# A change to a kernel

A Trainium2 kernel in raw Bass. Each change is traced through the code before it is run; then its result is given, and at the end why.

## The inputs

From the reference program:

~~~python
D_MODEL = 1024
BATCH = 1
SEQ = 256
DEPTH = 1
RET_HEADS = 4
RET_DK = 128
RET_DV = 256
RET_CHUNK = 128
ROPE_BASE = 10000.0
ATT_PATTERNS = ((128, 1), (512, 4), (2048, 16))
ATT_GROUPS = 3
ATT_HEADS_PER_GROUP = 4
ATT_HEADS = ATT_GROUPS * ATT_HEADS_PER_GROUP
ATT_DH = 128
ATT_QBLOCK = 128
REL_BUCKETS = 32
REL_MAX_EXACT = REL_BUCKETS // 2
REL_MAX_DIST = 2048
N_EXPERTS = 32
TOP_K = 4
D_EXPERT = D_MODEL
SWIGLU_LIMIT = 7.0
SWIGLU_ALPHA = 1.702
MOE_BLOCK = 128
EPS = 1e-6
GN_EPS = 1e-5
RET_QK_W = RET_HEADS * RET_DK
RET_V_W = RET_HEADS * RET_DV
ATT_W = ATT_HEADS * ATT_DH
ATT_OUT_W = ATT_HEADS_PER_GROUP * ATT_DH
IN_SPLITS = (RET_QK_W, RET_QK_W, RET_V_W, RET_V_W, ATT_W, ATT_W, ATT_W, D_MODEL, D_MODEL)
IN_W = 9728
DEPTH_2 = 2
N_MIXERS = 2
HEAD_DIM = 64
N_MIX_HEADS = 12
W_MIX = N_MIX_HEADS * HEAD_DIM
N_MEM_HEADS = 4
W_MEM = N_MEM_HEADS * HEAD_DIM
N_MEM = 256
GMLP_CHUNK = 128
MOBA_BLOCK = 256
MOBA_TOPK = 3
MOBA_Q_BLOCK = 64
LN_EPS = 1e-5
def setup_inputs(seed=0):
    out = dict(first_inputs(seed))
    for name, value in second_inputs(seed + 1).items():
        if name != "x":
            out[name + "_2"] = value
    return out
def setup_inputs(seed=0):
    import zlib
    import numpy as np
    out = dict(_drawn_inputs(seed))
    spreads = {}
    factors = {'g_mix': 4.208,
     'rel_bias': 5.609,
     'g_ffn': 3.565,
     'b_router': 5.51,
     'b_mlp1': 8.0,
     'b_mlp2': 45.157,
     'g_final': 2.715,
     'a_ln_v_g_2': 89.906,
     'a_ln_v_b_2': 91.574,
     'a_b_s_2': 8.948,
     'mem_2': 2.758,
     'w_mem_kv_2': 2.694}
    for name, (base, spread) in spreads.items():
        noise = np.random.default_rng([zlib.crc32(name.encode()), seed]).standard_normal(out[name].shape)
        drawn = base * np.exp(spread * noise) if base else spread * noise
        out[name] = __import__('jax').numpy.asarray(drawn.astype(out[name].dtype))
    for name, factor in factors.items():
        out[name] = (out[name] * factor).astype(out[name].dtype)
    return out
~~~

## The kernel

This version passes the check below. Parts that the changes do not touch are left out, as marked.

~~~python
import math
from contextlib import ExitStack
import numpy as np
import concourse.bass as bass
from concourse import mybir
FP32 = mybir.dt.float32
F32R = mybir.dt.float32r
I32 = mybir.dt.int32
ALU = mybir.AluOpType
ACT = mybir.ActivationFunctionType
AX = mybir.AxisListType
P = 128
S = 256
T = S // P
D = 1024
KC = D // P
N = 512
# ... lines 18 to 22 left out
E = 32
# ... lines 24 to 28 left out
HEADS, DH = 12, 64
# ... lines 30 to 36 left out
BANKS = 8
WIDE = 256
UNIT = SLOT // 2
BUFFERS = 4
# ... lines 41 to 69 left out
    half = RDK // 2
# ... lines 71 to 90 left out
class Job:
    def __init__(self, name, by, slots, units):
        self.name, self.by, self.slots, self.units = name, by, slots, units
        self.twin_before = None
        self.index = self.bank = self.freed = self.before = self.hi = None
        self.apart, self.ahead = False, 1
class Jobs:
    def __init__(self, banks):
        self.banks, self.turn = list(banks), 0
        self.list, self.by_name, self.counts, self.last_in = [], {}, {"act": 0, "dve": 0}, {}
        self.jobs = self.highs = self.parts = self.taken = 0
        self.slots, self.units, self.released, self.raw_released = [], [], {}, {}
# ... lines 103 to 113 left out
        for part in range(parts):
# ... lines 115 to 118 left out
    def rows(self, w, col, n=N):
        per = SLOT // n
        total = w.shape[0] // P
        return [self._slot("rows", w[P * k:P * min(k + per, total), col:col + n].rearrange("(k p) n -> p k n", p=P)) for k in range(0, total, per)]
# ... lines 123 to 126 left out
    def add(self, name, by, slots=(), bank=None, high=False, twin=False):
        job = Job(name, by, list(slots), [u for q in slots for u in self.slots[q][2]])
        job.index = self.jobs
        self.jobs += 1
        if bank is None:
            if twin:
                self.turn += self.turn % 2
            bank = self.banks[self.turn % len(self.banks)]
            self.turn += 2 if twin else 1
        job.bank, job.before = bank, self.last_in.get(bank)
# ... lines 137 to 141 left out
        job.freed = self.counts[by]
        if high:
            self.highs += 1
            job.hi = self.highs
        self.list.append(job)
        self.by_name[name] = job
        self._release(job)
        return job
    def pair(self, name, by, slots, apart=False, ahead=1):
        for t in range(T):
            job = self.add(f"{name}t{t}", by, slots)
            job.apart, job.ahead = apart, ahead
    def piece(self, name, by, slots):
        job = Job(name, by, list(slots), [])
# ... lines 156 to 162 left out
        job.freed = self.taken
# ... lines 164 to 178 left out
    def full(self, name):
        return self.by_name[name].index + 1
    def sequence(self):
        passed, later = 0, []
        head = [n for n, job in enumerate(self.list) if (job.name == self.opens if self.opens else 0 in job.units)][0]
# ... lines 184 to 187 left out
        raw = [n for n, job in enumerate(self.list[:head]) if job.slots]
# ... lines 189 to 191 left out
        for n, job in enumerate(self.list):
# ... lines 193 to 197 left out
            if n == head:
                for u in range(2, BUFFERS):
                    yield from split(u)
            before, after = job.units, []
            if job.apart:
                shared = len(job.units) - BUFFERS
                if job.name[-1] == "0":
                    before = job.units[:shared]
                else:
                    before, after = job.units[shared:shared + job.ahead], job.units[shared + job.ahead:]
            for u in (*later, *before) if job.units else before:
                if u == passed:
                    passed += 1
                    if u + BUFFERS < len(self.units):
                        yield from split(u + BUFFERS)
# ... lines 213 to 216 left out
class Stream:
    def __init__(self, nc, sem, jobs, ring, ring_slots, high, low, here=(), aside=()):
        self.aside, self.aside_here = list(aside), sem("aside_here") if aside else None
        self.nc, self.jobs, self.ring, self.ring_slots, self.high, self.low = nc, jobs, ring, ring_slots, high, low
        self.full, self.part, self.taken = sem("full"), sem("part_done"), sem("slot_taken")
# ... lines 222 to 224 left out
        self.hi_ready, self.lo_ready = sem("hi_ready"), sem("lo_ready")
# ... lines 226 to 228 left out
    def wait_freed(self, eng, name):
        job = self.jobs.by_name[name]
        eng.wait_ge(self.freed[job.by], job.freed)
# ... lines 232 to 246 left out
    def load(self, sp, q):
        kind, src, _ = self.jobs.slots[q]
        if self.aside_of(q) is None and q >= self.ring_slots:
# ... lines 250 to 253 left out
            else:
                sp.wait_ge(self.lo_ready, self.jobs.slots[old][2][-1] + 1)
        k, n = src.shape[1], src.shape[2]
        sp.dma_start(self.slot(q)[:, 0:k * n].rearrange("p (k n) -> p k n", n=n), src).then_inc(self.here_of(q)[0], 16)
    def views(self, u):
        q, part, chunks, n = self.jobs.units[u]
        if self.jobs.slots[q][0] == "wide":
            raw = self.slot(q).rearrange("p (k n) -> p k n", k=KC)[:, :, P * part:P * part + P]
            return raw, *(b[:, u % BUFFERS, :].rearrange("p (k n) -> p k n", k=KC) for b in (self.high, self.low))
        raw = self.slot(q)[:, UNIT * part:UNIT * part + chunks * n]
        return raw, self.high[:, u % BUFFERS, 0:chunks * n], self.low[:, u % BUFFERS, 0:chunks * n]
    def split_high(self, act, u):
        raw, hi, _ = self.views(u)
        self.wait_here(act, self.jobs.units[u][0])
        if u >= BUFFERS:
            self.wait_tensor(act, self.jobs.released[u - BUFFERS])
        self.nc.scalar.copy(hi, raw).then_inc(self.hi_ready, 1)
    def split_low(self, dve, u):
        raw, hi, lo = self.views(u)
        dve.wait_ge(self.hi_ready, u + 1)
        self.nc.vector.tensor_tensor(lo, raw, hi.bitcast(FP32), ALU.subtract).then_inc(self.lo_ready, 1)
    def start(self, pe, job):
        if job.before is not None:
            pe.wait_ge(self.freed[job.before.by], job.before.freed)
        if job.twin_before is not None:
            pe.wait_ge(self.freed[job.twin_before.by], job.twin_before.freed)
    def natural(self, pe, jobs, outs, xh, xl, ready=None, part=slice(None), opened=0, only=None, second_tile=None):
        units = jobs[0].units
        total = sum(self.jobs.units[u][2] for u in units)
        shared = len(units) - BUFFERS if jobs[0].apart else len(units)
# ... lines 284 to 288 left out
        for u, tiles, final in passes:
            _, _, chunks, n = self.jobs.units[u]
            pe.wait_ge(self.lo_ready, u + 1)
# ... lines 292 to 296 left out
            for c in range(chunks):
                if u == units[0] and only is not None and c == only:
                    return
                if u == units[0] and c < opened:
                    k += 1
                    continue
                hi, lo = (b[:, u % BUFFERS, n * c:n * c + n] for b in (self.high, self.low))
                for t in tiles:
                    s = slice(P * t, P * t + P)
                    self.nc.tensor.matmul(outs[t], xh[:, k, s], hi, start=k == 0, stop=False)
                    self.nc.tensor.matmul(outs[t], xh[:, k, s], lo, start=False, stop=False)
                    last = self.nc.tensor.matmul(outs[t], xl[:, k, s], hi, start=False, stop=k == total - 1)
# ... lines 309 to 313 left out
    def transposed(self, pe, job, bank, xh, xl, opened=0, only=None):
        for a, u in enumerate(job.units):
            pe.wait_ge(self.lo_ready, u + 1)
            for k in range(opened if a == 0 else 0, KC):
                if only is not None and k == only:
                    return
                out = bank[:, S * a:S * a + S]
                hi, lo = (b[:, u % BUFFERS, P * k:P * k + P] for b in (self.high, self.low))
                self.nc.tensor.matmul(out, hi, xh[:, k, :], start=k == 0, stop=False)
# ... lines 323 to 328 stand in the diff
            for k in range(KC):
                hi, lo = (b[:, u % BUFFERS, P * k:P * k + P] for b in (self.high, self.low))
                out = banks[:, N * a:N * a + N]
                if k:
                    self.nc.tensor.matmul(out[:, 0:S], lo, both[:, k, 0], start=False, stop=False)
                last = self.nc.tensor.matmul(out, hi, both[:, k].rearrange("p h s -> p (h s)"), start=k == 0, stop=k == KC - 1)
                if k == 0:
                    self.nc.tensor.matmul(out[:, 0:S], lo, both[:, k, 0], start=False, stop=False)
# ... lines 337 to 359 left out
def keep_busy(nc, M, bank, n):
    common = M["common"]
    for _ in range(n):
        nc.tensor.matmul(bank[:, 0:2 * P], common[:, 0:P], common[:, 0:2 * P], start=True, stop=True)
# ... lines 364 to 374 left out
def mixer(nc, M, A, scratch):
    x_sb, bank, small = M["x"], M["bank"], M["small"]
# ... lines 377 to 385 left out
    M = dict(M, mixer=ctx.enter_context(nc.sbuf_tensor("mixer_consts", [P, TABLE_W["mixer"]], FP32)))
    ring = ctx.enter_context(nc.sbuf_tensor("mixer_ring", [P, RING_MIX * SLOT], FP32))
    high = ctx.enter_context(nc.sbuf_tensor("mixer_w_hi", [P, BUFFERS, UNIT], F32R))
    low = ctx.enter_context(nc.sbuf_tensor("mixer_w_lo", [P, BUFFERS, UNIT], F32R))
# ... lines 390 to 428 left out
    jobs = Jobs(range(BANKS - 1))
# ... lines 430 to 446 left out
        for half in range(2):
# ... lines 448 to 453 left out
    def column(g, k):
        job = jobs.by_name["col1" if g else "col0a" if k < 4 else "col0b"]
        n = k if g else k % 4
        return job, bank[job.bank][:, n:n + 1]
    for name, col in (("rq", 0), ("rk", 512), ("rv0", 1024), ("rv1", 1536)):
        jobs.pair(name, "dve" if name in ("rq", "rk") else "act", jobs.rows(w_in, col))
# ... lines 460 to 463 left out
    for n in range(2):
        jobs.pair(f"rg{n}", "act", jobs.rows(w_in, 2048 + N * n))
        some_ada()
    units = [(h, t) for h in range(RH) for t in range(T)]
# ... lines 468 to 478 left out
    for g in range(AG - 1):
        jobs.pair(f"av{g}", "act", jobs.rows(w_in, 6144 + N * g))
        if g == 0:
            for n in range(4):
                jobs.add(f"retT{n}", "dve", high=True)
# ... lines 484 to 489 left out
    for u in range(len(units) + 1):
# ... lines 491 to 496 left out
        if filler and u < len(units):
            divided_at[len(jobs.units) + BUFFERS] = u
            for _ in range(2 if u == 1 else 1):
                name, by, w, col = filler.pop(0)
                jobs.pair(name, by, jobs.rows(w, col, WIDE if name[:2] == "gb" else N))
# ... lines 502 to 504 left out
        if u:
            jobs.add(f"ao{u - 1}", "dve", high=True)
        some_ada()
    assert not filler and not ada_left
    for half in range(2):
        jobs.pair(f"to{half}", "dve", jobs.rows(A["w_att_o"][0], N * half), apart=half == 1, ahead=2)
    for t in range(T):
        for half in range(2):
            jobs.add(f"mT{t}{half}", "dve", high=True)
# ... lines 514 to 518 left out
    for half in range(2):
        jobs.pair(f"wo{half}", "dve", jobs.rows(A["w_o"][0], N * half), apart=True, ahead=3)
    with ctx:
        def sem(name):
            return M["semaphore"]("mix_" + name)
        stream = Stream(nc, sem, jobs, [(ring, SLOT * n) for n in range(RING_MIX)], RING_MIX, high, low, aside=[(base, 0), (base, SLOT)])
        full, freed_by_act, freed_by_dve = stream.full, stream.freed["act"], stream.freed["dve"]
# ... lines 526 to 535 left out
        def high_places(job, b, parts=None):
# ... lines 537 to 544 left out
        def on_sync(sp):
# ... lines 546 to 555 left out
            sp.wait_ge(full, jobs.full("ao7"))
            for k in range(AHEAD):
                up_load(sp, M, A, 0, k)
        def on_gpsimd(pool):
# ... lines 560 to 569 left out
            pool.wait_ge(full, jobs.full("ao7"))
# ... lines 571 to 580 left out
        def on_scalar(act):
# ... lines 582 to 587 left out
            for what, job in jobs.sequence():
# ... lines 589 to 600 left out
                if job.by != "act":
                    if name in ("col0a", "col0b"):
                        act.wait_ge(freed_by_act, jobs.by_name["nT11"].freed)
# ... lines 604 to 673 left out
        def on_vector(dve):
# ... lines 675 to 688 left out
            def divide(u):
# ... lines 690 to 693 left out
                pr = probs[:, u % 2, :, 0:w]
                nc.vector.tensor_scalar(pr, pr, rsum[:, u % 2:u % 2 + 1], None, ALU.mult).then_inc(probs_ready, 1)
            def take(job):
# ... lines 697 to 699 left out
                for k in range(2):
                    rows, c = slab[:, D * k:D * k + D], cs[:, 2 * j + k:2 * j + k + 1]
# ... lines 702 to 720 left out
            for what, job in jobs.sequence():
# ... lines 722 to 734 left out
                if job.hi:
                    dve.wait_ge(full, job.index + 1)
                    dve.wait_ge(xh_ready, job.hi)
# ... lines 738 to 742 left out
                if job.by != "dve":
                    if name[:2] == "ga":
                        half, t = int(name[2]), int(name[4])
                        cols = slice(N * half, N * half + N)
                        wait_freed(dve, f"ro{half}t{t}")
                        wait_freed(dve, name)
                        nc.vector.scalar_tensor_tensor(m1[:, t, cols], sig[:, t, cols], 1.0, m1[:, t, cols], ALU.add, ALU.mult).then_inc(ga_applied, 1)
# ... lines 750 to 773 left out
                if name in ("col0a", "col0b"):
# ... lines 775 to 780 left out
                    for k in [*part, None]:
                        if k is not None:
                            nc.vector.tensor_scalar(hT[:, k, :], nT[:, k, :], scale[:, k:k + 1], shift[:, k:k + 1], ALU.mult, ALU.add).then_inc(h_value, 1)
                        low = part[-1] if k is None else k - 1
                        if low >= part[0]:
                            dve.wait_ge(h_value, low + 1)
                            dve.wait_ge(hx_high, low + 1)
                            nc.vector.tensor_tensor(xl[:, low, :], hT[:, low, :], xh[:, low, :].bitcast(FP32), ALU.subtract).then_inc(hx_low, 1)
# ... lines 789 to 804 left out
                if name[:2] in ("rq", "rk"):
# ... lines 806 to 815 left out
                    lo, hi = rot[:, t, i, :, 0:64], rot[:, t, i, :, 64:128]
# ... lines 817 to 823 left out
                    nc.vector.tensor_tensor(hi, hi, rtmp[:, 1], ALU.add).then_inc(rot_ready, 1)
# ... lines 825 to 855 left out
                cols = slice(N * half, N * half + N)
                dve.wait_ge(full, job.index + 1)
                if name.startswith("to"):
                    wait_freed(dve, f"gb{2 * half + 1}t{t}")
                    nc.vector.scalar_tensor_tensor(sig[:, t, cols], sig[:, t, cols], 1.0, b, ALU.add, ALU.mult).then_inc(freed_by_dve, 1)
                    dve.wait_ge(freed_by_dve, job.freed)
                    dve.wait_ge(ga_applied, 2 * T)
                    nc.vector.scalar_tensor_tensor(m1[:, t, cols], sig[:, t, cols], 0.5, m1[:, t, cols], ALU.mult, ALU.add).then_inc(merged_ready, 1)
                elif name.startswith("wo"):
# ... lines 865 to 869 left out
                    nc.vector.tensor_tensor(moved[:, t, :], b, rows_mod[:, 0, cols], ALU.mult).then_inc(freed_by_dve, 1)
                    dve.wait_ge(freed_by_dve, job.freed)
                    nc.vector.tensor_tensor(x_sb[:, t, cols], x_sb[:, t, cols], moved[:, t, :], ALU.add).then_inc(x_ready, 1)
# ... lines 873 to 875 left out
        def on_tensor(pe):
# ... lines 877 to 883 left out
            short = {"pT70": 1, "ao7": 1, "to0t0": 1}
            for job in jobs.list:
# ... lines 886 to 1019 left out
                else:
# ... lines 1021 to 1028 left out
                    elif name.startswith("to"):
                        wait_freed(pe, "ao7")
# ... lines 1031 to 1061 left out
def experts(nc, M, A, mixed):
    x_sb, psum, bank, small = M["x"], M["psum"], M["bank"], M["small"]
    ctx = ExitStack()
    ring = ctx.enter_context(nc.sbuf_tensor("expert_ring", [P, RING * SLOT - AHEAD * WIDE_SLOT], FP32))
    M = dict(M, expert_ring=ring)
    arena = ctx.enter_context(nc.sbuf_tensor("expert_arena", [P, 8928], FP32))
# ... lines 1068 to 1087 left out
    gates = free(arena, 8320, T, E)
# ... lines 1089 to 1094 left out
    ident, ones, before = const(M, "ident"), const(M, "ones"), const(M, "before")
    halves, rows32 = const(M, "halves"), const(M, "rows32")
    numbers = const(M, "slots", ROUNDS, P)
    U, BA, BT, BY, BG = psum[:, 4 * N:6 * N], 4, 5, 6, 7
    PAIRS = E // 2
    jobs = Jobs([n for n in range(BANKS - 1) if n != mixed["last_bank"]])
    for t in range(T):
        for half in range(2):
# ... lines 1103 to 1106 left out
    with ctx:
        def sem(name):
            return M["semaphore"]("moe_" + name)
        full, freed_by_act, freed_by_dve = sem("full"), sem("freed_by_act"), sem("freed_by_dve")
# ... lines 1111 to 1123 left out
        def wait_freed(eng, name):
            job = jobs.by_name[name]
            eng.wait_ge(freed[job.by], job.freed)
# ... lines 1127 to 1142 left out
        def on_sync(sp):
# ... lines 1144 to 1149 left out
            def down_load(i, e, k, odd, free_first):
# ... lines 1151 to 1156 left out
                if k == 0:
                    sp.dma_start(M["ahead"][:, :].rearrange("p (k n) -> p k n", k=4), src).then_inc(odd_here[0], 16)
# ... lines 1159 to 1167 left out
            def raw_free(n):
                sp.wait_ge(mixed["lo_ready"], max(mixed["raw_split"][0:n]))
# ... lines 1170 to 1218 left out
        def on_scalar(act):
# ... lines 1220 to 1222 left out
            for t in range(T):
# ... lines 1224 to 1227 left out
                for half in range(2 if t == 0 else 0):
                    act.wait_ge(full, jobs.full(f"hT{t}{half}"))
                    nc.scalar.copy(actT[:, 4 * half:4 * half + 4, P * t:P * t + P], bank[jobs.by_name[f"hT{t}{half}"].bank].rearrange("p (k s) -> p k s", k=4)).then_inc(freed_by_act, 1)
# ... lines 1231 to 1277 left out
        def on_vector(dve):
            step = Chain(dve, step_sem)
            for half in range(2):
                dve.wait_ge(full, jobs.full(f"hT1{half}"))
                nc.vector.tensor_copy(actT[:, 4 * half:4 * half + 4, P:2 * P], bank[jobs.by_name[f"hT1{half}"].bank].rearrange("p (k s) -> p k s", k=4)).then_inc(freed_by_dve, 1)
# ... lines 1283 to 1289 left out
            for t in range(T):
                dve.wait_ge(full, jobs.full(f"lg{t}"))
                dve.wait_ge(mixed["freed_by_dve"], mixed["brow"])
                nc.vector.scalar_tensor_tensor(logits[:, t, :], bank[jobs.by_name[f"lg{t}"].bank][:, 0:E], rstd[:, t:t + 1], M["rows_logit"], ALU.mult, ALU.add).then_inc(freed_by_dve, 1)
# ... lines 1294 to 1320 left out
            def gate(r, e):
                for t in range(T):
                    nc.vector.scalar_tensor_tensor(gated[:, t, :], numbers[:, bass.ds(r, 1), :].rearrange("p o s -> p (o s)"), place[:, t, bass.ds(e, 1)],
                                                   gates[:, t, bass.ds(e, 1)].to_broadcast([P, P]), ALU.is_equal, ALU.mult).then_inc(gated_ready, 1)
# ... lines 1325 to 1327 left out
            def activate(i):
                dve.wait_ge(up_used, (i + 1) * UP)
                both = U.rearrange("p (n two) -> p n two", two=2)
                nc.vector.tensor_scalar(glu, both[:, :, 0], LIMIT, None, ALU.min).then_inc(glu_ready, 1)
                nc.vector.tensor_scalar(lin, both[:, :, 1], LIMIT, -LIMIT, ALU.min, ALU.max).then_inc(lin_ready, 1)
# ... lines 1333 to 1393 left out
        def on_tensor(pe):
            def start(name):
                job = jobs.by_name[name]
                if job.before is not None:
                    pe.wait_ge(freed[job.before.by], job.before.freed)
                return bank[job.bank]
# ... lines 1400 to 1426 left out
            def open_sums(r):
                if isinstance(r, int):
                    for name in jobs.by_name:
# ... lines 1430 to 1434 left out
            def gather(pairs, part, first_of_all=False, busy=0):
                keep_busy(nc, M, bank[BG], busy)
# ... lines 1437 to 1467 left out
            def down(i, j, n, last_of_round=False):
                here = last_here if last_of_round else odd_here if j else down_here
                nc.tensor.matmul(bank[BY], own[:, j, :], b2, start=True, stop=False)
                for k in range(KC):
                    if k % 4 == 0:
                        rows = last_rows(M, k // 4) if last_of_round else down_rows(M, j, k // 4)
                        pe.wait_ge(here[k // 4], (n + 1) * (32 if j and k and not last_of_round else 16))
                    for h in range(2):
                        last = nc.tensor.matmul(bank[BY][CAP * h:CAP * h + CAP, :], aT[:, k % 4, CAP * (k // 4):CAP * (k // 4) + CAP], rows[k % 4][:, N * h:N * h + N], start=False, stop=k == KC - 1)
# ... lines 1477 to 1498 left out
            def first_up(r):
# ... lines 1500 to 1506 left out
                if not later:
                    keep_busy(nc, M, bank[BG], 5)
# ... lines 1509 to 1525 left out
            def last_expert(r):
# ... lines 1527 to 1534 left out
                keep_busy(nc, M, bank[BG], 2)
# ... lines 1536 to 1559 left out
def load_ahead(sp, M, i, n, src):
    dst = M["ahead"][:, SLOT * n:SLOT * n + SLOT].rearrange("p (k n) -> p k n", n=src.shape[2])
# ... lines 1562 to 1565 left out
def layer(nc, M, A, i, out=None, summed=None, above=None):
    x_sb, bank, small = M["x"], M["bank"], M["small"]
# ... lines 1568 to 1570 left out
    CAT, HID, MEM = KC, KC, 2 * KC
    X = 2 * KC if i else 0
    arena = M["shared"]
    high = ctx.enter_context(nc.sbuf_tensor(f"layer{i}_w_hi", [P, BUFFERS, UNIT], F32R))
    low = ctx.enter_context(nc.sbuf_tensor(f"layer{i}_w_lo", [P, BUFFERS, UNIT], F32R))
    both = ctx.enter_context(nc.sbuf_tensor(f"layer{i}_x_parts", [P, HID + FC2, 2, S], F32R))
    xh, xl = both[:, :, 0, :], both[:, :, 1, :]
    rows = free(M["base"], 0, 4, D)
# ... lines 1579 to 1587 left out
    sums = M["psum"][:, 0:T * D].rearrange("p (t d) -> p t d", t=T)
# ... lines 1589 to 1594 left out
    jobs = Jobs(range(BANKS))
    w_kv, w_in = A["w_mem_kv_2"], A["b_w_in_2" if i else "a_w_in_2"][0]
    units = [("mem", 0, t) for t in range(T)]
# ... lines 1598 to 1607 left out
    def transposes(name, half_first=False):
        for t, half in [(t, h) for h in range(2) for t in range(T)] if half_first else [(t, h) for t in range(T) for h in range(2)]:
            jobs.add(f"{name}{t}{half}", "dve", high=True)
    if i == 0:
        jobs.banks, jobs.first = list(range(BANKS // 2, BANKS)), 1
        transposes("xT", half_first=True)
        jobs.banks, jobs.turn = list(range(BANKS)), BANKS // 2
        jobs.pair("vn0", "act", jobs.rows(w_in, W_MIX))
        transposes("memT")
        jobs.pair("vn1", "act", jobs.rows(w_in, W_MIX + N, W_MIX - N))
# ... lines 1618 to 1621 left out
        jobs.pair("un0", "act", jobs.rows(w_in, 0))
        jobs.add("qm", "act", jobs.wide(w_in, 2 * W_MIX))
        jobs.pair("un1", "act", jobs.rows(w_in, N, W_MIX - N))
# ... lines 1625 to 1628 left out
        jobs.pair("vm0", "act", jobs.rows(w_kv[0], W_MEM, W_MEM))
        weights_over(0)
        for n in range(3):
            jobs.add(f"mixT{n}", "dve", high=True)
        jobs.add("ao0", "dve", high=True)
        weights_over(1)
        jobs.add("ao1", "dve", high=True)
    else:
        jobs.turn = above["turn"]
        for t, half in ((0, 0), (0, 1), (1, 0), (1, 1)):
            if (t, half) == (1, 1):
                jobs.add("v_0t0", "act")
            jobs.add(f"xT{t}{half}", "dve", high=True)
        jobs.add("v_0t1", "act")
        jobs.opens = "v_0t1"
        jobs.add("qm", "act", jobs.wide(w_in, 3 * W_MIX))
        fill = [(f"{what}{n}", at + WIDE * n) for n in range(3) for what, at in (("q_", 0), ("k_", W_MIX), ("v_", 2 * W_MIX)) if (what, n) != ("v_", 0)]
        def some():
            if fill:
                name, col = fill.pop(0)
                if name[0] == "v":
                    jobs.pair(name, "act", jobs.rows(w_in, col, WIDE))
                else:
                    jobs.add(name, "act", jobs.wide(w_in, col))
        for u in range(len(units) + 1):
# ... lines 1654 to 1656 left out
                scores(u)
            if u:
                jobs.add(f"ao{u - 1}", "dve", high=True)
            some()
            if u == len(units) - 3:
                some()
        assert not fill
    for half in range(2):
        jobs.pair(f"pr{half}", "dve", jobs.rows(A["w_mix_out_2"][i], N * half), apart=half == 1, ahead=1 if i else 3)
    if i == 0:
        jobs.add("km1", "act", jobs.wide(w_kv[1], 0))
        transposes("yT")
        jobs.pair("vm1", "act", jobs.rows(w_kv[1], W_MEM, W_MEM))
    else:
        transposes("yT")
    w_ffn = A["w_ffn_in_2"][i]
    for n in range(F2 // WIDE):
        jobs.add(f"fg{n}", "dve", jobs.wide(w_ffn, WIDE * n), twin=True)
        jobs.add(f"fu{n}", "dve", jobs.wide(w_ffn, F2 + WIDE * n), twin=True)
    for half in range(2):
        jobs.pair(f"fo{half}", "dve", jobs.rows(A["w_ffn_out_2"][i], N * half), apart=half == 1)
    with ctx:
# ... lines 1679 to 1682 left out
        slots = [(M["ahead"], 0), (M["ahead"], SLOT), (M["shared"], 9728), (M["kept"], 0)]
        stream = Stream(nc, sem, jobs, slots, RING_LAYER, high, low, M["ahead_here"][i])
        full, freed_by_act, freed_by_dve, wait_freed = stream.full, stream.freed["act"], stream.freed["dve"], stream.wait_freed
# ... lines 1686 to 1693 left out
        def two_banks(job):
            return M["psum"][:, N * job.bank:N * job.bank + 2 * N].rearrange("p (a h s) -> p a h s", a=2, h=2)
# ... lines 1696 to 1707 left out
        def on_sync(sp):
# ... lines 1709 to 1711 left out
            else:
                sp.wait_ge(above["lo_ready"], above["units"])
            for q in range(stream.loaded, len(jobs.slots)):
                stream.load(sp, q)
            if out is None:
# ... lines 1717 to 1719 left out
                for n, src in enumerate(first_slots(A, i + 1)):
                    old = max(q for q in range(len(jobs.slots)) if q % RING_LAYER == n)
                    sp.wait_ge(stream.lo_ready, jobs.slots[old][2][-1] + 1)
                    load_ahead(sp, M, i + 1, n, src)
            else:
                for t in range(T):
                    for half in range(2):
                        cols = slice(N * half, N * half + N)
                        sp.wait_ge(x_ready, 2 * (T + t) + half + 1)
                        sp.dma_start(out[0, P * t:P * t + P, cols], x_sb[:, t, cols]).then_inc(out_done, 16)
                sp.wait_ge(out_done, 16 * 2 * T)
        def on_gpsimd(pool):
            if i == 0:
                pool.wait_ge(fin_ready, 1)
                for n, name in enumerate(("a_ln_v_g_2", "a_ln_v_b_2")):
# ... lines 1735 to 1741 left out
            for n, name in enumerate(("ln_mix_g_2", "ln_mix_b_2", "ln_ffn_g_2", "ln_ffn_b_2")):
                pool.dma_start(rows[:, n, :].unsqueeze(1), A[name][i:i + 1, :].partition_broadcast(P)).then_inc(rows_here, 16)
            pool.wait_ge(rows_here, 64)
        def rows_high(act, name):
            job = jobs.by_name[name]
            act.wait_ge(full, job.index + 1)
            dst, src = two_parts(job, bank[job.bank], xh)
            nc.scalar.copy(dst, src).then_inc(xh_ready, 1)
        def rows_low(dve, name):
            job = jobs.by_name[name]
            dve.wait_ge(full, job.index + 1)
            dve.wait_ge(xh_ready, job.hi)
            dst, src = two_parts(job, bank[job.bank], xl)
            nc.vector.tensor_tensor(dst, src, two_parts(job, bank[job.bank], xh)[0].bitcast(FP32), ALU.subtract).then_inc(freed_by_dve, 1)
        def raw_values(n):
            return first_values(M)[:, UNIT * n:UNIT * n + UNIT].rearrange("p (a h s) -> p a h s", a=2, h=2)
        def values_high(act):
            act.wait_ge(M["values_here"], 16)
            act.wait_ge(above["full"], above["taken_in"])
            for n in range(2):
                nc.scalar.copy(both[:, 2 * n:2 * n + 2], raw_values(n)).then_inc(values_hi, 1)
        def values_low(dve):
            for n in range(2):
                dve.wait_ge(values_hi, n + 1)
                nc.vector.tensor_tensor(both[:, 4 + 2 * n:6 + 2 * n], raw_values(n), both[:, 2 * n:2 * n + 2].bitcast(FP32), ALU.subtract).then_inc(values_lo, 1)
        if i:
            values_hi, values_lo = sem("values_hi"), sem("values_lo")
            M["aside"].update(rows_high=rows_high, rows_low=rows_low, values_high=values_high, values_low=values_low)
        def on_scalar(act):
# ... lines 1771 to 1783 left out
            if i == 0:
                act.wait_ge(summed["up_used"], E * UP)
                for u in range(BUFFERS):
                    stream.split_high(act, u)
            for what, job in jobs.sequence():
                if what == "split":
                    if job >= BUFFERS or i:
                        stream.split_high(act, job)
                    continue
                name, b = job.name, bank[job.bank]
                pair = b.rearrange("p (a s) -> p a s", a=2)
                if name == "km0":
# ... lines 1796 to 1802 stand in the diff
                        final_roots()
                        act.wait_ge(scale_ready, 1)
                    continue
                if name.startswith("fg"):
                    n = int(name[2:])
                    if n >= 2:
# ... lines 1809 to 1822 left out
                if name[:2] in ("sa", "sb"):
# ... lines 1824 to 1827 left out
                    for n in range(2):
# ... lines 1829 to 1831 left out
                        last = nc.scalar.activation(dst, pair[:, n, :] if kind == "mem" else dst, ACT.Exp, bias=negmax[:, u % 2, at:at + 1], scale=scale, accum_out=lsum[:, u % 2, at:at + 1])
                        if n == 1 and kind == "mem":
                            last.then_inc(freed_by_act, 1)
                        elif n == 1:
                            last.then_inc(exp_ready, 1)
                    continue
                if job.by != "act":
                    if i == 0 and name == "fo1t0":
                        M["aside"]["values_high"](act)
# ... lines 1841 to 1846 stand in the diff
                act.wait_ge(full, job.index + 1)
                if name[:2] in ("vn", "un"):
                    n, t = int(name[2]), int(name[4])
                    w = W_MIX - N if n else N
                    dst = v_nat if name[0] == "v" else u_nat
                    last = nc.scalar.activation(dst[:, t, N * n:N * n + w], b[:, 0:w], ACT.Gelu_apprx_tanh, scale=rstd[:, t:t + 1])
                elif name == "qm":
                    last = nc.scalar.mul(qmT, pair, DH ** -0.5)
                elif name.startswith("km"):
                    last = nc.scalar.copy(free(M["kv"], 1024 * int(name[2]), 2, N_MEM), pair)
                elif name.startswith("vm"):
                    last = nc.scalar.copy(free(M["kv"], 1024 * int(name[2]) + 512, 2, W_MEM)[:, int(name[4]), :], b[:, 0:W_MEM])
                elif name.startswith("q_"):
                    n = int(name[2])
                    last = nc.scalar.mul(qT[:, 2 * n:2 * n + 2, :], pair, DH ** -0.5)
                elif name.startswith("k_"):
                    n = int(name[2])
                    last = nc.scalar.copy(kT[:, 2 * n:2 * n + 2, :], pair)
# ... lines 1865 to 1871 left out
        def on_vector(dve):
            step = Chain(dve, step_sem)
            roots = [0]
            def gain(t, half):
                cols = slice(N * half, N * half + N)
                nc.vector.tensor_tensor(x_sb[:, t, cols], sums[:, t, cols], g_fin[:, cols], ALU.mult).then_inc(fin_ready, 1)
# ... lines 1878 to 1887 left out
            def norm(t, pieces, v, g, b, ready):
# ... lines 1889 to 1895 left out
                for half in range(2):
                    cols = slice(w * half, w * half + w)
                    nc.vector.scalar_tensor_tensor(v[:, cols], v[:, cols], root[:, t:t + 1], b[:, cols], ALU.mult, ALU.add).then_inc(ready, 1)
            def divide(u):
# ... lines 1900 to 1906 left out
                pr = probs[:, u % 2, :, 0:w]
                nc.vector.tensor_tensor(pr, pr, lsum[:, u % 2, :].unsqueeze(2).to_broadcast([P, 4, w]), ALU.mult).then_inc(probs_ready, 1)
# ... lines 1909 to 1914 left out
            def hidden_low(n):
                dve.wait_ge(hid_ready, n + 1)
                dve.wait_ge(hid_high, n + 1)
                places = (slice(None), slice(HID + 2 * n, HID + 2 * n + 2), slice(None))
# ... lines 1919 to 1921 left out
            for what, job in jobs.sequence():
                if what == "split":
                    if job == BUFFERS and i == 0:
# ... lines 1925 to 1928 left out
                pair = b.rearrange("p (a s) -> p a s", a=2)
                if name == "xT00" and i == 0:
# ... lines 1931 to 1933 left out
                        gain(part % T, part // T)
                if name == "km0":
                    step.sync()
                    dve.wait_ge(v_rows_here, 32)
                    for tile in range(T):
                        norm(tile, 2, v_nat[:, tile, :], v_rows[:, 0, :], v_rows[:, 1, :], v_ready)
# ... lines 1940 to 1946 stand in the diff
                        divide(int(name[2:]) + 1)
                    continue
                if name.startswith("vn"):
                    n, t = int(name[2]), int(name[4])
                    wait_freed(dve, name)
                    step.mark(nc.vector.bn_stats(stats[:, t, n, :], v_nat[:, t, N * n:min(N * n + N, W_MIX)]))
                    continue
                if name[:2] in ("sa", "sb"):
# ... lines 1955 to 1957 left out
                    src = pair
                    if kind == "self":
# ... lines 1960 to 1962 left out
                        nc.vector.tensor_tensor(src, pair[:, :, 0:w], mask, ALU.add).then_inc(freed_by_dve, 1)
# ... lines 1964 to 1987 left out
                elif name.startswith("sv"):
# ... lines 1989 to 1991 left out
                    for j in range(4):
                        g = 4 * n + j
                        cols = u_nat[:, :, DH * g:DH * g + DH]
                        last = nc.vector.scalar_tensor_tensor(cols, b.rearrange("p (g c d) -> p g c d", g=4, c=T)[:, j], bsT[:, g:g + 1], cols, ALU.add, ALU.mult)
# ... lines 1996 to 1998 left out
                elif name[:2] in ("pr", "fo"):
                    half, t = int(name[2]), int(name[4])
                    if name == "pr0t0" and i == 0:
                        dve.wait_ge(normal_ready, T)
                    cols = x_sb[:, t, N * half:N * half + N]
                    nc.vector.scalar_tensor_tensor(cols, cols, ALPHA, b, ALU.mult, ALU.add).then_inc(freed_by_dve, 1)
                    dve.wait_ge(freed_by_dve, job.freed)
                    step.mark(nc.vector.bn_stats(stats[:, t, half, :], cols))
# ... lines 2007 to 2012 stand in the diff
                        norm(t, 2, x_sb[:, t, :], rows[:, r, :], rows[:, r + 1, :], x_ready)
                elif name.startswith("fu"):
                    n = int(name[2:])
                    halves_of(job, hid[:, n % 2, :])
                    wait_freed(dve, name)
# ... lines 2018 to 2023 left out
        def on_tensor(pe):
            def pair_of(job, at, ready=None, part=slice(None), opened=0, only=None):
                other = jobs.by_name[job.name[:-1] + "1"]
                if not part.start and not opened:
                    stream.start(pe, other)
# ... lines 2029 to 2035 stand in the diff
            def open_next(job):
                following = [j for j in jobs.list[jobs.list.index(job):] if j.units]
                ahead = following[0]
                stream.start(pe, ahead)
                wait_freed(pe, "xT11")
                if ahead.name[0] == "v":
                    opened[ahead.name] = 2
                    pair_of(ahead, X, only=2)
                else:
                    opened[ahead.name] = 4
                    stream.transposed(pe, ahead, bank[ahead.bank], xh[:, X:X + KC, :], xl[:, X:X + KC, :], only=4)
# ... lines 2047 to 2051 left out
            def values_of(job, begin, end):
                t, b = int(job.name[4]), bank[job.bank]
                rows_of = slice(P * t, P * t + P)
                for k in range(begin, end):
# ... lines 2056 to 2058 left out
                    hi, lo = (both[:, at + k // 2, k % 2, :] for at in (0, 4))
                    nc.tensor.matmul(b[:, 0:WIDE], xh[:, X + k, rows_of], hi, start=k == 0, stop=False)
                    nc.tensor.matmul(b[:, 0:WIDE], xh[:, X + k, rows_of], lo, start=False, stop=False)
                    last = nc.tensor.matmul(b[:, 0:WIDE], xl[:, X + k, rows_of], hi, start=False, stop=k == KC - 1)
                return last
            for job in jobs.list:
                name, b = job.name, bank[job.bank]
                if i and name == "xT10":
                    values = jobs.by_name["v_0t0"]
                    first_into(values)
# ... lines 2069 to 2074 stand in the diff
                    open_next(job)
                if name == early:
                    first = jobs.by_name["pr0t0"]
                    stream.start(pe, first)
                    if i:
                        wait_freed(pe, f"ao{units.index(('self', 1, 1))}")
                    pair_of(first, CAT, None if i else joined, begun)
                if name == "pr0t0":
                    if i:
                        keep_busy(nc, M, bank[jobs.by_name["ao6"].bank], 1)
                        wait_freed(pe, f"ao{len(units) - 1}")
                    pair_of(job, CAT, None if i else joined, slice(begun.stop, None))
                    continue
                if name not in opened:
                    first_into(job)
                if name in short:
                    keep_busy(nc, M, b, short[name])
# ... lines 2092 to 2112 left out
                elif name[:3] == "v_0":
                    last = values_of(job, opened.get(name, 0), KC)
                elif name[:2] in ("vn", "un", "v_"):
                    wait_freed(pe, "xT11")
                    pair_of(job, X, opened=opened.get(name, 0))
                    continue
                elif name[:2] in ("q_", "k_", "qm"):
                    wait_freed(pe, "xT11")
                    stream.transposed(pe, job, b, xh[:, X:X + KC, :], xl[:, X:X + KC, :], opened.get(name, 0))
# ... lines 2122 to 2137 left out
                elif name[:2] in ("sa", "sb"):
# ... lines 2139 to 2142 left out
                    r = slice(DH * part, DH * part + DH)
# ... lines 2144 to 2170 left out
                        last = nc.tensor.matmul(b[:, T * DH * j:T * DH * (j + 1)], wsT[:, g, :], v_nat[:, :, DH * g:DH * g + DH], start=True, stop=True)
                elif name.startswith("mixT"):
                    n = int(name[4])
                    wait_freed(pe, f"sv{n}")
                    for a in range(2):
                        for t in range(T):
# ... lines 2177 to 2182 stand in the diff
                    pair_of(job, CAT)
                    continue
                elif name.startswith("fo"):
                    pair_of(job, HID, lambda n: pe.wait_ge(hid_low, n + 1))
                    continue
                last.then_inc(full, 1)
        return Stage(on_sync, on_gpsimd, on_scalar, on_vector, on_tensor, x_ready=x_ready, lo_ready=stream.lo_ready, units=len(jobs.units),
# ... lines 2190 to 2212 left out
def program(nc, A, out):
    scratch = nc.dram_tensor("bias_by_distance", (AG * AH, TAB), FP32, kind="Internal").ap()
    with ExitStack() as ctx:
        def sb(name, shape, dt=FP32):
            return ctx.enter_context(nc.sbuf_tensor(name, shape, dt))
        psum = ctx.enter_context(nc.psum_tensor("psum", [P, BANKS * N], FP32))
        M = {
            "psum": psum,
            "bank": [psum[:, N * n:N * n + N] for n in range(BANKS)],
# ... lines 2222 to 2229 left out
            "up_here": [ctx.enter_context(nc.semaphore(f"up_here{k}")) for k in range(UP)],
# ... lines 2231 to 2243 left out
        M["ahead"] = sb("slots_ahead", [P, 2 * SLOT])
# ... lines 2245 to 2256 left out
    arrays, A = {}, {}
# ... lines 2258 to 2261 left out
        A[name] = nc.dram_tensor(f"in_{name}_dram", a.shape, _mybir.dt.from_np(a.dtype), kind="ExternalInput").ap()
# ... lines 2263 to 2266 left out
~~~

## The check

Each version is built for the chip and then run in the instruction-level simulator with its race detector on. The run must end, and the outputs must be finite and agree with the reference within bounds. A version can fail by a data race, a semaphore race, a deadlock, NaN or inf, wrong values, a read of memory that it has not written, or a refusal by the build. The simulator fills memory that was never written with NaN and refuses most reads of bytes that still belong to an earlier tile.

## Change 1, to the kernel above

~~~diff
--- before.py
+++ after.py
@@ -323,6 +323,17 @@
                 self.nc.tensor.matmul(out, hi, xl[:, k, :], start=False, stop=False)
                 last = self.nc.tensor.matmul(out, lo, xh[:, k, :], start=False, stop=k == KC - 1)
             last.then_inc(self.full if u == job.units[-1] else self.part, 1)
+    def twin_tile(self, pe, job, banks, both, t):
+        cols = slice(P * t, P * t + P)
+        for a, u in enumerate(job.units):
+            pe.wait_ge(self.lo_ready, u + 1)
+            out = banks[:, N * a:N * a + N].rearrange("p (h s) -> p h s", h=2)
+            for k in range(KC):
+                hi, lo = (b[:, u % BUFFERS, P * k:P * k + P] for b in (self.high, self.low))
+                last = self.nc.tensor.matmul(out[:, :, cols], hi, both[:, k, :, cols], start=k == 0, stop=False)
+                last = self.nc.tensor.matmul(out[:, 0, cols], lo, both[:, k, 0, cols], start=False, stop=k == KC - 1)
+            if t == T - 1:
+                last.then_inc(self.full if u == job.units[-1] else self.part, 1)
     def twin(self, pe, job, banks, both):
         for a, u in enumerate(job.units):
             pe.wait_ge(self.lo_ready, u + 1)
@@ -1796,7 +1807,7 @@
                     for tile in range(T):
                         take_root(tile)
                 if job.hi:
-                    if i and name[:3] == "xT0":
+                    if i and name[1:3] == "T0":
                         continue
                     rows_high(act, name)
                     if name == "xT11" and i == 0:
@@ -1841,6 +1852,9 @@
                     if i == 0 and name == "fo1t1":
                         for half in range(2):
                             M["aside"]["rows_high"](act, f"xT0{half}")
+                    if i and name == "pr1t1":
+                        for half in range(2):
+                            rows_high(act, f"yT0{half}")
                     if name.startswith("pr1t") or name.startswith("fo1t"):
                         take_root(int(name[4]))
                     continue
@@ -1940,7 +1954,7 @@
                 if name == "pr0t0":
                     dve.wait_ge(rows_here, 64)
                 if job.hi:
-                    if i and name[:3] == "xT0":
+                    if i and name[1:3] == "T0":
                         continue
                     rows_low(dve, name)
                     if name[:2] == "ao" and i and int(name[2:]) + 1 < len(units):
@@ -2007,6 +2021,9 @@
                     if name == "fo1t1" and i == 0:
                         for part in range(2):
                             M["aside"]["rows_low"](dve, f"xT0{part}")
+                    if name == "pr1t1" and i:
+                        for part in range(2):
+                            rows_low(dve, f"yT0{part}")
                     if half:
                         step.sync()
                         r = 0 if name[0] == "p" else 2
@@ -2029,7 +2046,7 @@
                 stream.natural(pe, (job, other), [bank[j.bank][:, 0:jobs.slots[j.slots[0]][1].shape[2]] for j in (job, other)], xh[:, at:, :], xl[:, at:, :], ready, part, opened, only)
             early = f"pT{len(units) - 1}:0" if i else "ao1"
             begun = slice(0, 2)
-            short = {"ao7": 1, "yT10": 5, "fg0": 3} if i else {"xT00": 1, "pT0:0": 2}
+            short = {"ao7": 1} if i else {"xT00": 1, "pT0:0": 2}
             def joined(n):
                 wait_freed(pe, "ao1" if n == 3 else f"mixT{n}")
             opened = {}
@@ -2069,6 +2086,13 @@
                     keep_busy(nc, M, bank[values.bank], 6)
                     opened["v_0t0"] = 5
                     values_of(values, 0, 5)
+                if i and name == "yT10":
+                    gates = jobs.by_name["fg0"]
+                    stream.start(pe, gates)
+                    keep_busy(nc, M, bank[gates.bank], 6)
+                    wait_freed(pe, "yT01")
+                    stream.twin_tile(pe, gates, M["psum"][:, N * gates.bank:N * gates.bank + 2 * N], both, 0)
+                    opened["fg0"] = 0
                 if job.units and name[-2:] == "t1":
                     continue
                 if i and name[:2] == "sa" and int(name[2:]) < len(units) - 1:
@@ -2177,6 +2201,9 @@
                             last = nc.tensor.transpose(b[:, S * a + P * t:S * a + P * t + P], u_nat[:, t, P * (2 * n + a):P * (2 * n + a) + P], ident)
                 elif name[:2] in ("fg", "fu"):
                     wait_freed(pe, "yT11")
+                    if i and name == "fg0":
+                        stream.twin_tile(pe, job, M["psum"][:, N * job.bank:N * job.bank + 2 * N], both, 1)
+                        continue
                     stream.twin(pe, job, M["psum"][:, N * job.bank:N * job.bank + 2 * N], both)
                     continue
                 elif name.startswith("pr"):
~~~

### Trace

Step 1. Hunks in order.
- New `twin_tile(pe, job, banks, both, t)`: per unit it waits `lo_ready`, then writes half of each h block in one of two banks. It increments `part` or `full` only at `t == T - 1`.
- `on_scalar`, `if i and name[1:3] == "T0"`: layer 1 skips `rows_high` at yT00 and yT01 as well as xT00 and xT01.
- `on_scalar`, `pr1t1`: two calls of `rows_high(act, "yT0…")` before `take_root(1)`.
- `on_vector`: the same skip for `rows_low`.
- `on_vector`, `pr1t1`: two calls of `rows_low` before `step.sync()` and the norm.
- `short` loses yT10:5 and fg0:3 for layer 1.
- `on_tensor`, before yT10: start fg0's banks, `keep_busy` 6, wait yT01, `twin_tile(..., 0)`, then `opened["fg0"] = 0`.
- `on_tensor`, fg0: `twin_tile(..., 1)` replaces `twin`.

Step 2. PSUM arithmetic. One bank holds 512 fp32, viewed as h=2 by s=256. Tile 0 writes columns 0:128 and 256:384, tile 1 writes 128:256 and 384:512. Tile 1's k=0 matmul has `start=True`. Does it destroy tile 0? The Trainium skill's PSUM page says the start flag clears written bits over the bank and the written quadrants, but not data. Tile 0 has finished k=0..7 on both banks by then and adds nothing more, so its sums stay. Within a tile, k=0 sets the bits in both h blocks, the low product adds into h=0, and k=1..7 add. The sum is hi·xh + lo·xh in h=0 and hi·xl in h=1, as in `twin`.

Step 3. Stop flags. The hi matmul never has stop, and the last low matmul names only h=0. The same PSUM page says the last flag has no effect on hardware. What the simulator does with a column that never sees it is not stated; it remains a small open risk.

Step 4. Operands of tile 0. `wait_freed(pe, "yT01")` needs `rows_low` of yT01, which itself waits `xh_ready` at `job.hi`. Both high and low parts of columns 0:128 are therefore written before PE reads them. Tile 1 waits on yT11. Both reads are covered.

Step 5. Do the moved row copies break counter order? The list order is pr1t0, pr1t1, yT00, yT01, yT10, yT11, fg0, fu0. On Vector, pr1t1's `freed_by_dve` increment precedes the yT00 and yT01 increments, and these precede yT10's. `xh_ready` on Scalar keeps the same order. Counts match `job.freed` and `job.hi`.

Step 6. Does waiting for yT00 inside pr1t1 close a cycle? PE's yT00 and yT01 transpose tile 0, whose root and norm run at pr1t0 on Scalar and Vector, earlier on both queues. The exact PE wait for yT is left out; tile 0's data do not need the tile 1 norm. Nothing printed closes a cycle here.

Step 7. fg0's banks. `stream.start` waits for the former users of both banks. Banks rotate over 8, and yT10 and yT11 take the two turns just before fg0, so neither shares a bank with it. `keep_busy` writes the first of fg0's banks after that wait, and the starts of tile 0 and tile 1 overwrite it. `opened["fg0"]` skips only a second `first_into`.

Step 8. Now the weights. `twin_tile` for t=0 runs over both units of fg0, with `pe.wait_ge(self.lo_ready, u + 1)` on each. Who produces these before yT10? A `wide` slot of 8 by 256 columns holds two units of 1024 elements, so fg0 has units g0, g1 and fu0 has g2, g3. pr1 reads 1024 rows by 512 columns in two slots of two units each: p0, p1, p2, p3. With `BUFFERS = 4`, g0 = p0+4 and g1 = p1+4.

Step 9. Run `sequence()` over these jobs. In layer 1, pr1 is `apart=True` with `ahead=1`, so `shared = 4 - 4 = 0`.
- pr1t0: `before = units[:0]`, empty.
- pr1t1: `before = units[0:1] = [p0]`, `after = units[1:4] = [p1, p2, p3]`. Passing p0 yields the split of g0, ahead of the pr1t1 item.
- yT00 to yT11 have no units. The loop is `for u in (*later, *before) if job.units else before`, so they walk only their empty `before`.
- fg0 has units, so here `(*later, *before)` first walks p1, p2, p3 and yields g1, g2, g3.

Lines 213 to 216, which store `after`, are left out. The printed conditional makes sense only if `later` is held across jobs without units: a carry flushed at the next job whatever its kind would need no condition. On that reading g1 is split after the yT11 item on both queues.

Step 10. Follow g1 with the changed PE order.
- PE, before the yT10 transposes: g0 passes, eight k steps run, then a=1 waits for `lo_ready >= g1 + 1`.
- `lo_ready` for g1 comes from Vector's `split_low(g1)`, after its yT10 and yT11 items.
- Vector's yT10 item is `rows_low`, which begins `dve.wait_ge(full, job.index + 1)`.
- Scalar's yT10 item is `rows_high` with the same wait, and its split of g1 also lies behind it.
- `full` for yT10 is incremented only by PE's yT10 instructions, queued behind the blocked wait.

No other instruction raises `full` meanwhile: tile 0's `twin_tile` raises nothing, and pr1t1, yT00 and yT01 stop at yT01's index + 1, one short of the value for yT10. PE waits on Vector, Vector waits on PE.

Step 11. Does the old code meet this? There fg0's first wait on g1 comes in `twin` after yT11, when both engines can move on to the splits. The changed order adds the early demand, while `ahead=1` for layer 1 stays as it was and allows only g0 before the yT items.

Step 12. Remaining places. Were g1 available, buffer reuse would be sound: g0 and g1 stay in their buffers because `part` and `full` rise only after tile 1, so `released` still means both tiles were read. Removing entries of `short` drops only filler matmuls.

Step 13. Weighing. Bank arithmetic, counters, operand waits and buffer release all hold. The cycle at g1 is independent of timing, given the carry of `later` that the printed loop implies. The unseen lines are the only doubt, since a flush right after pr1t1 would free it. The stop flag is a lesser doubt. The forecast is a hang in layer 1, with PE in `twin_tile` for tile 0 before yT10.

Verdict before the run: it deadlocks (chance of passing: 27 in 100).

### Result

The version deadlocked.

~~~text
DeadlockException: Deadlock detected!
simulate(): machine quiescent with 39 timeline(s) still parked — deadlock:
  core 0 I-11365: parked on SemWait { wait: SyncWait { sync_type: semaphore, id: 237, ant_name: Some("layer1_lo_ready"), wait_mode: sem_ge_imm, wait_value: Some(28), wait_reg: None }, receive_overhead_ns: 29 }
  core 0
~~~

## Why change 1 failed

Another version passed the same check. Against the failing version:

~~~diff
--- before.py
+++ after.py
@@ -1673,7 +1673,7 @@
                 some()
         assert not fill
     for half in range(2):
-        jobs.pair(f"pr{half}", "dve", jobs.rows(A["w_mix_out_2"][i], N * half), apart=half == 1, ahead=1 if i else 3)
+        jobs.pair(f"pr{half}", "dve", jobs.rows(A["w_mix_out_2"][i], N * half), apart=half == 1, ahead=2 if i else 3)
     if i == 0:
         jobs.add("km1", "act", jobs.wide(w_kv[1], 0))
         transposes("yT")
~~~

In layer 1, `qm` and the eight `fill` jobs use units 0 to 17, `pr0` 18 to 21, `pr1` 22 to 25 and `fg0` 26 and 27. With `ahead=1`, `sequence()` yields, of `fg0`'s two splits, only split 26 before `pr1t1`. Passing 23, which yields split 27, is deferred. The `yT` jobs have no units, so `(*later, *before) if job.units else before` leaves it until `fg0`.

The changed PE order runs `twin_tile(..., 0)` before the `yT10` transposes. At its second unit, `pe.wait_ge(self.lo_ready, u + 1)` asks for 28. Split 27 sits behind the `yT10` and `yT11` items on Scalar and Vector, which wait for `full` that PE raises only later. The message's `wait_value: Some(28)` fits; I-11365 is likely this PE wait, but its engine is not named, and a Sync slot load waiting for unit 27 would ask for the same value.

The repair's `ahead=2` makes `pr1t1` pass 22 and 23, so splits 26 and 27 both precede the `yT` items. That removes the cycle and cures the fault. The rule comes from the code: each queue meets its waits in order, and these wait on each other. A chip would hang as well (not run), since the cycle uses only real semaphore waits.

The trace in hindsight. The forecast was right, for the right cause. Steps 8 to 10 decided it; g1 is unit 27, so `g1 + 1` is the 28 of the message. 

Step 9 rested on the left-out lines that store `later`; the result bears out the carry across jobs without units. Step 6 rested partly on left-out PE lines for `yT`; the passing version keeps the moved row copies and passed. Step 3's doubt about stop flags is settled for the simulator, since the passing version has the same matmuls. For the chip, the PSUM page says that `last_mm` has no observable effect on hardware.

To carry over. When a consumer of weight units moves ahead of jobs on the tensor queue, number the units and check that each split it awaits stands, in the Scalar and Vector sequence, before any item that waits for those jobs.
